# Software pipeline of the tensor-engine stream: one hardware loop for all groups, padded ends, gates moved onto evictions, block-diagonal output products

A Trainium2 kernel in Tile, reviewed for correctness before it was run.

## The reference

~~~python
import numpy as np
def setup_inputs():
    batch, heads, seq, dim = (8, 12, 1024, 64)
    return {'Q': np.random.randn(batch, heads, seq, dim).astype(np.float32), 'K': np.random.randn(batch, heads, seq, dim).astype(np.float32), 'V': np.random.randn(batch, heads, seq, dim).astype(np.float32), 'stride': 64}
def reference(Q: np.ndarray, K: np.ndarray, V: np.ndarray, stride: int) -> np.ndarray:
    batch, heads, seq, dim = Q.shape
    scale = 1.0 / np.sqrt(dim)
    result = np.zeros_like(V)
    for i in range(seq):
        attend_positions = np.arange(0, seq, stride)
        q = Q[:, :, i:i + 1, :].copy()
        k = K[:, :, attend_positions, :].copy()
        v = V[:, :, attend_positions, :].copy()
        scores = np.einsum('bhqd,bhkd->bhqk', q, k) * scale
        weights = np.exp(scores - np.max(scores, axis=-1, keepdims=True))
        weights = weights / (np.sum(weights, axis=-1, keepdims=True) + 1e-10)
        result[:, :, i, :] = np.einsum('bhqk,bhkd->bhqd', weights, v)[:, :, 0, :]
    return result.astype(np.float32)
import numpy as _np_drawn
_drawn = setup_inputs
def setup_inputs():
    _np_drawn.random.seed(228257001)
    return _drawn()
~~~

## The kernel before

This version passed the check below.

~~~python
import dataclasses
import math
from contextlib import ExitStack
import concourse.bass as bass
import concourse.tile as tile
from concourse import bass_utils, mybir
from concourse._compat import with_exitstack
FP32 = mybir.dt.float32
BF16 = mybir.dt.bfloat16
I16 = mybir.dt.int16
I32 = mybir.dt.int32
AF = mybir.ActivationFunctionType
ALU = mybir.AluOpType
def _ap_with(ap: bass.AP, new_ap, extra_offset: int = 0) -> bass.AP:
    return dataclasses.replace(
        ap, ap=[list(p) for p in new_ap], offset=ap.offset + extra_offset
    )
def _copy(nc, out: bass.AP, in_: bass.AP):
    sides = [
        mybir.BassSymbolicTensorAccessPattern(
            ap=side.ap, dtype=side.dtype, bass_ap=side,
            is_dma=True, for_custom_bir_dma=True,
        )
        for side in (in_, out)
    ]
    return nc.sync.add_instruction(
        mybir.InstDMACopy(
            name=nc.get_next_instruction_name(), engine=mybir.EngineType.SP,
            ins=sides[:1], outs=sides[1:], queue="qSPDynamicHW",
            mode="Copy",
        )
    )
class Program:
    ENGINES = ("PE", "DVE", "ACT", "POOL", "SP")
    def __init__(self, nc, tc):
        self.nc, self.tc, self.ops = nc, tc, []
        self.writer, self.readers = {}, {}
    def op(self, engine, fn, reads=(), writes=(), after=(), lane=None, gate=None, gates=(), looped=False, last=False):
        i = len(self.ops)
        deps, own = set(after), set()
        for k in reads:
            deps.add(self.writer.get(k))
            own.add(self.writer.get(k))
        for k in writes:
            deps.update(self.readers.get(k, ()))
            deps.add(self.writer.get(k))
            own.add(self.writer.get(k))
        deps.discard(None)
        for k in reads:
            self.readers.setdefault(k, []).append(i)
        for k in writes:
            self.writer[k], self.readers[k] = i, []
        self.ops.append(dict(
            engine=engine, fn=fn, lane=lane or engine, deps=deps, own=own,
            gate=gate, gates=gates, last=last, looped=looped,
        ))
        return i
    def plan(self):
        known = {e: {} for e in self.ENGINES}
        before = {e: {} for e in self.ENGINES}
        signals = set()
        carriers = {}
        for i, o in enumerate(self.ops):
            if o["gate"]:
                carriers.setdefault(o["gate"], []).append(i)
        def learn(e, d):
            for k, v in self.ops[d]["done"].items():
                known[e][k] = max(known[e].get(k, -1), v)
        for i, o in enumerate(self.ops):
            e, waits, gate_waits = o["engine"], [], list(o["gates"])
            for gate, n in o["gates"]:
                assert carriers[gate][n - 1] < i, (i, gate, n)
                learn(e, carriers[gate][n - 1])
            for d in sorted(o["deps"], reverse=True):
                p = self.ops[d]
                if p["lane"] == e and (e == "PE" or d not in o["own"]):
                    continue
                if known[e].get(p["lane"], -1) >= d:
                    continue
                assert not o["looped"], ("needs more gates", i, e, d, p["lane"])
                while d is not None and self.ops[d]["gate"]:
                    later = (j for j in range(d + 1, i) if self.ops[j]["lane"] == p["lane"])
                    d = next(later, None)
                if d is None:
                    raise AssertionError(("nothing behind the gate", i, e, p["gate"]))
                else:
                    waits.append(d)
                learn(e, d)
            o["waits"], o["gates"] = waits, gate_waits
            signals.update(waits)
            done = dict(known[e])
            if o["lane"] == e:
                for k, v in before[e].items():
                    done[k] = max(done.get(k, -1), v)
                before[e] = done
            done[o["lane"]] = i
            o["done"] = done
        counts = {}
        for i, o in enumerate(self.ops):
            transfer = o["lane"] != o["engine"]
            o["step"] = 16 if transfer else int(i in signals or o["engine"] == "PE" or o["last"])
            if o["gate"]:
                assert not transfer and i not in signals, (i, o)
                o["step"] = 0
            assert o["step"] or o["gate"] or not o["looped"], (i, o)
            if o["step"]:
                counts[o["lane"]] = counts.get(o["lane"], 0) + o["step"]
            o["count"] = counts.get(o["lane"], 0)
        return counts, list(carriers)
    def emit(self, loop, taken):
        nc = self.nc
        engines = {
            "PE": nc.tensor, "DVE": nc.vector, "ACT": nc.scalar,
            "POOL": nc.gpsimd, "SP": nc.sync,
        }
        counts, names = self.plan()
        sems = {lane: nc.alloc_semaphore(f"at_{lane}") for lane in counts}
        gates = {name: nc.alloc_semaphore(f"gate_{name}") for name in names}
        with self.tc.tile_critical(no_gpsimd_drain=True):
            for e in ("ACT", "DVE", "POOL"):
                engines[e].addr_align(128, max_nops=0)
            begun = False
            for o in self.ops:
                if o["looped"]:
                    if not begun:
                        loop(sems, gates)
                        begun = True
                    continue
                for gate, n in o["gates"]:
                    assert o["engine"] == "PE"
                    engines[o["engine"]].wait_ge(gates[gate], n - begun * taken.get(gate, 0))
                for d in o["waits"]:
                    p = self.ops[d]
                    engines[o["engine"]].wait_ge(sems[p["lane"]], p["count"])
                r = o["fn"]()
                if o["gate"]:
                    r.then_inc(gates[o["gate"]], 1)
                elif o["step"]:
                    r.then_inc(sems[o["lane"]], o["step"])
            nc.sync.wait_ge(sems["ACT"], counts["ACT"])
        stores = [(sems[lane], n) for lane, n in counts.items() if lane.startswith("out")]
        return stores, [*sems.values(), *gates.values()]
@with_exitstack
def kernel_body(
    ctx: ExitStack,
    tc: tile.TileContext,
    Q: bass.AP,
    K: bass.AP,
    V: bass.AP,
    stride: int,
    out: bass.AP,
):
    nc = tc.nc
    B, H, S, D = Q.shape
    NK = S // stride
    scale = 1.0 / math.sqrt(D)
    P = 128
    HG = 4
    NG = B * H // HG
    NC = NG // 2
    SD = S * D
    TURN = 2
    assert B * H == NG * HG and S == 1024 and D == 64 and NK == 16 and NG % TURN == 0
    QBUFS = 11
    OBUFS = 8
    RUN = 2
    sb = ctx.enter_context(tc.tile_pool(name="sb", bufs=1))
    ps = ctx.enter_context(tc.tile_pool(name="ps", bufs=1, space=bass.MemoryType.PSUM))
    edge = sb.tile([P, 32], FP32, name="edge")
    qn = [sb.tile([P, 32 * D], FP32, name=f"qn{i}") for i in range(QBUFS)]
    out_all = [sb.tile([P, RUN, 2, 16, D], FP32, name=f"out_sb{i}") for i in range(OBUFS // RUN)]
    out_sb = [out_all[i // RUN][:, i % RUN] for i in range(OBUFS)]
    k_raw = sb.tile([P, NC, D], FP32, name="k_raw")
    v_raw = sb.tile([P, NC, D], FP32, name="v_raw")
    qb = [sb.tile([P, 32 * D], BF16, name=f"qb{i}") for i in range(2)]
    qt = [sb.tile([P, 32 * D], BF16, name=f"qt{i}") for i in range(2)]
    k_bf = sb.tile([P, NC, D], BF16, name="k_bf")
    k_r = sb.tile([P, NC, D], BF16, name="k_r")
    v_bf = sb.tile([P, NC, D], BF16, name="v_bf")
    v_rep = sb.tile([P, NC, 2, D], BF16, name="v_rep")
    identity = sb.tile([P, P], BF16, name="identity")
    perm_v = sb.tile([P, 2, 2, 2, 2, NK], BF16, name="perm_v")
    s_sel = sb.tile([P, 4], BF16, name="s_sel")
    mask = sb.tile([P, 4, D], BF16, name="mask")
    k_t = sb.tile([P, NG, 2, 4 * NK], BF16, name="k_t")
    v_all = [sb.tile([P, 4, D], BF16, name=f"v_all{i}") for i in range(2)]
    top = [sb.tile([P, 32], FP32, name=f"top{i}") for i in range(2)]
    low = sb.tile([P, 32, NK], FP32, name="low")
    ex = [sb.tile([P, 32, NK], FP32, name=f"ex{i}") for i in range(2)]
    total = [sb.tile([P, 32], FP32, name=f"total{i}") for i in range(2)]
    rec = [sb.tile([P, 32], FP32, name=f"rec{i}") for i in range(2)]
    wt = [sb.tile([P, 32, NK], BF16, name=f"wt{i}") for i in range(2)]
    wb = [sb.tile([P, 8, D], BF16, name=f"wb{i}") for i in range(2)]
    sc_ps = [ps.tile([P, 512], FP32, name=f"sc{i}") for i in range(2)]
    tp_ps = [ps.tile([P, 8, D], BF16, name=f"tp{i}") for i in range(2)]
    o_ps = ps.tile([P, 4, 512], FP32, name="o")
    prog = Program(nc, tc)
    op = prog.op
    stored = {}
    def load(g):
        n = 32
        op("SP", lambda: _copy(
            nc, qn[g % QBUFS],
            _ap_with(Q, [[HG * SD // n, n], [1, HG * SD // n]], g * HG * SD),
        ), writes=[f"qn{g % QBUFS}{h}" for h in range(2)], lane=f"q{g % QBUFS}")
    kv_src = [[stride * D, P], [2 * HG * SD, NC], [1, D]]
    def load_rows(name, tile_, src, lane):
        op("SP", lambda: nc.sync.dma_start(tile_, _ap_with(src, kv_src)),
           writes=[name], lane=lane)
    load_rows("k_raw", k_raw, K, f"out{OBUFS - 2}")
    load(0)
    load_rows("v_raw", v_raw, V, f"out{OBUFS - 1}")
    for g in range(1, QBUFS):
        load(g)
    op("POOL", lambda: nc.gpsimd.memset(identity, 0.0), writes=["identity"])
    op("POOL", lambda: nc.gpsimd.affine_select(
        out=identity, in_=identity, compare_op=ALU.not_equal, fill=1.0, base=0,
        pattern=[[-1, P]], channel_multiplier=1,
    ), reads=["identity"], writes=["identity"])
    id_v = identity.rearrange("p (c b a k) -> p c b a k", c=2, b=2, a=2)
    for c in range(2):
        for a in range(2):
            op("POOL", lambda c=c, a=a: nc.gpsimd.tensor_copy(
                out=perm_v[:, c, a],
                in_=id_v[:, c, :, a].unsqueeze(1).to_broadcast([P, 2, 2, NK]),
            ), reads=["identity"], writes=[f"perm{c}{a}"])
    op("DVE", lambda: nc.vector.memset(k_t, 0.0),
       writes=[f"k_t{m}{c}{s}" for m in range(2) for c in range(2) for s in range(4)])
    op("DVE", lambda: nc.vector.tensor_reduce(
        out=s_sel, in_=identity.rearrange("p (h s k) -> p s h k", h=2, s=4),
        op=ALU.max, axis=mybir.AxisListType.XY,
    ), reads=["identity"], writes=["s_sel"])
    op("POOL", lambda: nc.gpsimd.tensor_copy(
        out=mask, in_=s_sel.unsqueeze(2).to_broadcast([P, 4, D])
    ), reads=["s_sel"], writes=["mask"])
    halves = (slice(0, 4), slice(4, NC))
    def key_rows(m):
        part = halves[m]
        op("ACT", lambda: nc.scalar.copy(k_bf[:, part], k_raw[:, part]),
           reads=["k_raw"], writes=[f"k_bf{m}"])
        op("DVE", lambda: nc.vector.transpose(
            k_r[:, part].rearrange("p n d -> p (n d)").bitcast(I32),
            k_bf[:, part].rearrange("p n d -> p (n d)").bitcast(I32),
        ), reads=[f"k_bf{m}"], writes=[f"k_r{m}"])
    def keys(m, c, h, engine):
        part = halves[m]
        src, dst = 32 * (2 * c + h // 2), 32 * h
        col = 32 * (h % 2) + NK * (h // 2)
        fn = {
            "DVE": nc.vector.tensor_copy, "POOL": nc.gpsimd.tensor_copy, "ACT": nc.scalar.copy,
        }[engine]
        op(engine, lambda: fn(
            k_t[dst : dst + 32, 2 * part.start + c : 2 * part.stop : 2, :, col : col + NK],
            k_r[src : src + 32, part].rearrange(
                "p n (a k f) -> p a n f k", a=2, f=2
            )[:, h % 2],
        ), reads=[f"k_r{m}"], writes=[f"k_t{m}{c}{h}"])
    def value_rows(n):
        rows = o_ps[:, 2 * n : 2 * n + 2, 0 : NC // 2 * D].rearrange("p c (n d) -> p c n d", d=D)
        def products():
            for c in range(2):
                r = nc.tensor.matmul(
                    rows[:, c], lhsT=perm_v[:, c].rearrange("p a i b k -> p (a i b k)"),
                    rhs=v_bf[:, 6 * n : 6 * n + 6], start=True, stop=True,
                )
            return r
        op("PE", products, reads=["v_bf"] + [f"perm{c}{a}" for c in range(2) for a in range(2)],
           writes=[f"o{n}"])
        op("ACT", lambda: nc.scalar.copy(
            v_rep[:, 6 * n : 6 * n + 6].rearrange("p n c d -> p c n d"), rows
        ), reads=[f"o{n}"], writes=[f"v_rep{n}"])
    def values(g):
        op("POOL", lambda: nc.gpsimd.tensor_tensor(
            out=v_all[g % 2], in0=mask,
            in1=v_rep[:, g // 2, g % 2].unsqueeze(1).to_broadcast([P, 4, D]), op=ALU.mult,
        ), reads=["mask", f"v_rep{g // 12}"], writes=[f"v{g % 2}"])
    half = 16 * D
    def cast(g, shared):
        q, b = qn[g % QBUFS], qb[g % 2]
        if shared:
            op("ACT", lambda: nc.scalar.copy(b[:, half:], q[:, half:]),
               reads=[f"qn{g % QBUFS}1"], writes=[f"qb{g % 2}1"])
            op("POOL", lambda: nc.gpsimd.tensor_copy(out=b[:, 0:half], in_=q[:, 0:half]),
               reads=[f"qn{g % QBUFS}0"], writes=[f"qb{g % 2}0"])
        else:
            op("POOL", lambda: nc.gpsimd.tensor_copy(out=b, in_=q),
               reads=[f"qn{g % QBUFS}{h}" for h in range(2)],
               writes=[f"qb{g % 2}{h}" for h in range(2)])
    def transpose(g):
        k_in = {0: "00", 1: "01", 8: "10", 9: "11"}.get(g)
        words = qt[g % 2].bitcast(I32)
        op("DVE", lambda: nc.vector.transpose(
            _ap_with(words, [words.ap[0], [1, 2], [D, 16], [2, 32]]), qb[g % 2].bitcast(I32),
        ), reads=[f"qb{g % 2}0", f"qb{g % 2}1"] + [f"k_t{k_in}{h}" for h in range(4) if k_in],
           writes=[f"qt{g % 2}"], gate="turned")
    def score_products(g, k):
        for i in range(8):
            for f in range(2):
                r = nc.tensor.matmul(
                    _ap_with(
                        sc_ps[g % 2], [sc_ps[g % 2].ap[0], [64, 2], [1, 32]],
                        extra_offset=128 * (i // 2) + 32 * (i % 2),
                    ),
                    lhsT=_ap_with(qt[g % 2], [qt[g % 2].ap[0], [2, P]], extra_offset=2 * P * i + f),
                    rhs=k_t[:, k, f], start=f == 0, stop=f == 1,
                )
        return r
    def scores(g, looped):
        op("PE", None if looped else lambda: score_products(g, g),
           reads=[f"qt{g % 2}"] + [f"k_t{int(g >= 8)}{g % 2}{h}" for h in range(4)],
           writes=[f"sc{g % 2}"], gates=[("turned", g + 1)], looped=looped)
    def largest(g):
        s = sc_ps[g % 2].rearrange("p (t k) -> p t k", k=NK)
        m = top[g % 2]
        op("DVE", lambda: nc.vector.tensor_reduce(
            out=m, in_=s, op=ALU.max, axis=mybir.AxisListType.X,
        ), reads=[f"sc{g % 2}"], writes=[f"top{g % 2}"])
        op("DVE", lambda: nc.vector.tensor_tensor(
            out=low, in0=s, in1=m.unsqueeze(2).to_broadcast([P, 32, NK]), op=ALU.subtract,
        ), reads=[f"sc{g % 2}", f"top{g % 2}"], writes=["low"])
    def raise_(g):
        op("ACT", lambda: nc.scalar.activation(
            out=ex[g % 2], in_=low, func=AF.Exp, bias=0.0, scale=scale,
        ), reads=["low"], writes=[f"ex{g % 2}"])
    def sums(g):
        op("DVE", lambda: nc.vector.tensor_reduce(
            out=total[g % 2], in_=ex[g % 2], op=ALU.add, axis=mybir.AxisListType.X,
        ), reads=[f"ex{g % 2}"], writes=[f"total{g % 2}"])
        op("DVE", lambda: nc.vector.reciprocal(rec[g % 2], total[g % 2]),
           reads=[f"total{g % 2}"], writes=[f"rec{g % 2}"])
    def weights(g):
        op("POOL", lambda: nc.gpsimd.tensor_tensor(
            out=wt[g % 2], in0=ex[g % 2],
            in1=rec[g % 2].unsqueeze(2).to_broadcast([P, 32, NK]), op=ALU.mult,
        ), reads=[f"ex{g % 2}", f"rec{g % 2}"], writes=[f"wt{g % 2}"], gate="weighted")
    def turn_products(g):
        for c in range(4):
            r = nc.tensor.transpose(
                tp_ps[g % 2][:, 2 * c : 2 * c + 2].rearrange("p a b -> p (a b)"),
                wt[g % 2][:, 8 * c : 8 * c + 8].rearrange("p t k -> p (t k)"), identity,
            )
        return r
    def turn(g, looped):
        op("PE", None if looped else lambda: turn_products(g),
           reads=[f"wt{g % 2}", "identity"], writes=[f"tp{g % 2}"], gates=[("weighted", g + 1)], looped=looped)
    def spread(g):
        op("ACT", lambda: nc.scalar.copy(wb[g % 2], tp_ps[g % 2]),
           reads=[f"tp{g % 2}"], writes=[f"wb{g % 2}"])
    def output_products(g, n):
        v = v_all[g % 2].rearrange("p s d -> p (s d)")
        for c in range(2 * n, 2 * n + 2):
            for u in range(2):
                for a in range(2):
                    rows = slice(64 * a, 64 * a + 64)
                    to = o_ps[rows]
                    r = nc.tensor.matmul(
                        _ap_with(
                            to, [to.ap[0], [128, 2], [256, 2], [1, D]],
                            extra_offset=512 * c + D * u,
                        ),
                        lhsT=wb[g % 2][rows, 2 * c + u], rhs=v[rows], start=True, stop=True,
                    )
        return r
    def outputs(g, n, looped):
        op("PE", None if looped else lambda: output_products(g, n),
           reads=[f"wb{g % 2}", f"v{g % 2}"], writes=[f"o{n}"],
           gates=[(f"free{n}", g + 1)], looped=looped)
    def free(g, n):
        op("ACT", lambda: nc.scalar.nop(),
           reads=[f"wb{g % 2}"] * (n == 0) + [f"out{(g - 1) % OBUFS}.{n}"] * (g > 0), gate=f"free{n}")
    def evict(g, n):
        to = out_sb[g % OBUFS].rearrange("p b (c x) d -> p c b (x d)", c=4)
        half = slice(2 * n, 2 * n + 2)
        op("ACT", lambda: nc.scalar.copy(
            to[:, half], o_ps[:, half].rearrange("p c (b x) -> p c b x", b=2)
        ), reads=[f"o{n}"], writes=[f"out{g % OBUFS}.{n}"],
           after=[stored[g - OBUFS]] if g >= OBUFS and not n else [], last=g == NG - 1 and n == 1)
    def send(g, n):
        o = out_sb[g % OBUFS]
        return _copy(
            nc,
            _ap_with(out, [[16 * D, P], [2 * SD, 2 * n], [1, 16 * D]], g * HG * SD),
            _ap_with(o, [o.ap[0], [1, 1], [1, 32 * n * D]]),
        )
    def store(g, n):
        both = range(g, g + n)
        sent = op("SP", lambda: send(g, n), lane=f"out{g % OBUFS}",
                  reads=[f"out{i % OBUFS}.{n}" for i in both for n in range(2)])
        stored.update((i, sent) for i in both)
    def first_keys(c):
        for h in range(4):
            keys(0, c, h, "DVE" if h >= 2 else "ACT")
    key_rows(0)
    key_rows(1)
    first_keys(0)
    cast(0, True)
    transpose(0)
    first_keys(1)
    scores(0, False)
    for h in range(4):
        keys(1, 0, h, "ACT")
    cast(1, True)
    largest(0)
    raise_(0)
    transpose(1)
    scores(1, False)
    op("ACT", lambda: nc.scalar.copy(v_bf, v_raw), reads=["v_raw"],
       writes=["v_bf"])
    cast(2, True)
    sums(0)
    weights(0)
    value_rows(0)
    values(0)
    value_rows(1)
    early = dict(
        cast=(0, 1, 2), transpose=(0, 1), scores=(0, 1), largest=(0,), raise_=(0,), sums=(0,),
        weights=(0,), values=(0,),
    )
    DEPTH = 4
    turns = (NG - DEPTH) // TURN
    ahead = 1
    def queue(g):
        for n in range(g + QBUFS + ahead if g else QBUFS, g + QBUFS + ahead + 1):
            if n < NG:
                load(n)
        first = g - g % RUN
        if g == NG - 2:
            store(g, 1)
        elif g == NG - 3 or g % RUN == RUN - 1 and g < NG - 1:
            store(first, g - first + 1)
    def at(i, stage, lag):
        g = i - lag
        looped = DEPTH <= i < DEPTH + turns * TURN
        if not 0 <= g < NG or g in early.get(stage, ()):
            return
        if stage == "keys":
            if 2 <= i <= 3:
                for h in range(2):
                    keys(1, 1, 2 * (i - 2) + h, "ACT")
        elif stage == "cast":
            cast(g, False)
        elif stage == "scores":
            scores(g, looped)
        elif stage == "turn":
            turn(g, looped)
        elif stage in ("outA", "outB"):
            outputs(g, int(stage[-1] == "B"), looped)
        elif stage in ("evA", "evB"):
            evict(g, int(stage[-1] == "B"))
        elif stage in ("frA", "frB"):
            free(g, int(stage[-1] == "B"))
        else:
            dict(transpose=transpose, sums=sums, weights=weights, largest=largest, spread=spread,
                 raise_=raise_, queue=queue, values=values)[stage](g)
    ORDER = "transpose0 keys0 cast-1 turn3 spread3 sums2 outA4 largest1 evA4 frA3 outB4 evB4 values3 scores0 queue4 raise_1 frB3 weights2".split()
    for i in range(1, NG + DEPTH):
        for step in ORDER:
            name = step.rstrip("-0123456789")
            at(i, name, int(step[len(name):]))
    def pe_stream(sems, gates):
        pe = nc.tensor
        done = sems["PE"]
        with pe.Fori(0, turns) as turn_:
            for j in range(TURN):
                pe.wait_ge(gates["weighted"], j + 2)
                turn_products(j + 1).then_inc(done, 1)
                for n in range(2):
                    pe.wait_ge(gates[f"free{n}"], j + 1)
                    output_products(j, n).then_inc(done, 1)
                pe.wait_ge(gates["turned"], j + 1 + DEPTH)
                score_products(j + DEPTH, turn_ * TURN + (j + DEPTH)).then_inc(done, 1)
            for name in ("turned", "weighted", "free0", "free1"):
                pe.sem_inc(gates[name], -TURN)
    taken = dict.fromkeys(("turned", "weighted", "free0", "free1"), turns * TURN)
    pending, sems = prog.emit(pe_stream, taken)
    with tc.tile_critical(sync_engine=mybir.EngineType.Pool, no_gpsimd_drain=True) as landed:
        for sem, n in pending:
            nc.gpsimd.wait_ge(sem, n)
        nc.clear_and_free_semaphores(sems)
    tc.no_sync_barrier()
    end = send(NG - 1, 1)
    tc.declare_no_dep(end.ins, landed, reason="waits for the older stores alone")
_INS = ['Q', 'K', 'V', 'stride']
_OUTS = [((8, 12, 1024, 64), 'float32')]
_NUMBERS = {'stride': 64}
def kernel(**inputs):
    import numpy as _np
    import concourse.bacc as _bacc
    import concourse.tile as _tile
    from concourse import mybir as _mybir
    from concourse.bass_utils import run_bass_kernel_spmd as _run
    nc = _bacc.Bacc("TRN2", target_bir_lowering=False, num_devices=1)
    arrays, args = {}, []
    for name in _INS:
        if name in _NUMBERS:
            args.append(_NUMBERS[name])
            continue
        a = _np.ascontiguousarray(inputs[name])
        if a.dtype.kind in "iu":
            a = a.astype(_np.int64)
        arrays[f"in_{name}_dram"] = a
        args.append(nc.dram_tensor(f"in_{name}_dram", a.shape, _mybir.dt.from_np(a.dtype), kind="ExternalInput").ap())
    for i, (shape, dtype) in enumerate(_OUTS):
        dt = _mybir.dt.from_np(_np.dtype(dtype))
        args.append(nc.dram_tensor(f"out_{i}_dram", shape, dt, kind="ExternalOutput").ap())
    with _tile.TileContext(nc) as tc:
        kernel_body(tc, *args)
    r = _run(nc, [arrays], core_ids=[0])
    got = tuple(r.results[0][f"out_{i}_dram"] for i in range(len(_OUTS)))
    return got[0]
~~~

## The change

The change puts the tensor engine's steady work in one 13-turn loop, with no unrolled head or tail after it. Padding groups run at both ends, fed by zeroed tiles, four spare `k_t` rows and no-ops that carry the missing gate counts. The `free` gates move from separate ScalarE no-ops onto the evictions. Each pair of 64-row output products becomes one 128-row product against a block-diagonal `wb`, and key preparation is no longer split into two parts.

~~~diff
--- before.py
+++ after.py
@@ -34,9 +34,9 @@
     ENGINES = ("PE", "DVE", "ACT", "POOL", "SP")
     def __init__(self, nc, tc):
         self.nc, self.tc, self.ops = nc, tc, []
         self.writer, self.readers = {}, {}
-    def op(self, engine, fn, reads=(), writes=(), after=(), lane=None, gate=None, gates=(), looped=False, last=False):
+    def op(self, engine, fn, reads=(), writes=(), after=(), lane=None, gate=None, gates=(), times=1, looped=False, last=False):
         i = len(self.ops)
         deps, own = set(after), set()
         for k in reads:
             deps.add(self.writer.get(k))
@@ -51,9 +51,9 @@
         for k in writes:
             self.writer[k], self.readers[k] = i, []
         self.ops.append(dict(
             engine=engine, fn=fn, lane=lane or engine, deps=deps, own=own,
-            gate=gate, gates=gates, last=last, looped=looped,
+            gate=gate, gates=gates, times=times, last=last, looped=looped,
         ))
         return i
     def plan(self):
         known = {e: {} for e in self.ENGINES}
@@ -61,9 +61,9 @@
         signals = set()
         carriers = {}
         for i, o in enumerate(self.ops):
             if o["gate"]:
-                carriers.setdefault(o["gate"], []).append(i)
+                carriers.setdefault(o["gate"], []).extend([i] * o["times"])
         def learn(e, d):
             for k, v in self.ops[d]["done"].items():
                 known[e][k] = max(known[e].get(k, -1), v)
         for i, o in enumerate(self.ops):
@@ -106,9 +106,9 @@
             if o["step"]:
                 counts[o["lane"]] = counts.get(o["lane"], 0) + o["step"]
             o["count"] = counts.get(o["lane"], 0)
         return counts, list(carriers)
-    def emit(self, loop, taken):
+    def emit(self, loop):
         nc = self.nc
         engines = {
             "PE": nc.tensor, "DVE": nc.vector, "ACT": nc.scalar,
             "POOL": nc.gpsimd, "SP": nc.sync,
@@ -126,16 +126,16 @@
                         loop(sems, gates)
                         begun = True
                     continue
                 for gate, n in o["gates"]:
-                    assert o["engine"] == "PE"
-                    engines[o["engine"]].wait_ge(gates[gate], n - begun * taken.get(gate, 0))
+                    assert o["engine"] == "PE" and not begun
+                    engines[o["engine"]].wait_ge(gates[gate], n)
                 for d in o["waits"]:
                     p = self.ops[d]
                     engines[o["engine"]].wait_ge(sems[p["lane"]], p["count"])
                 r = o["fn"]()
                 if o["gate"]:
-                    r.then_inc(gates[o["gate"]], 1)
+                    r.then_inc(gates[o["gate"]], o["times"])
                 elif o["step"]:
                     r.then_inc(sems[o["lane"]], o["step"])
             nc.sync.wait_ge(sems["ACT"], counts["ACT"])
         stores = [(sems[lane], n) for lane, n in counts.items() if lane.startswith("out")]
@@ -181,17 +181,18 @@
     identity = sb.tile([P, P], BF16, name="identity")
     perm_v = sb.tile([P, 2, 2, 2, 2, NK], BF16, name="perm_v")
     s_sel = sb.tile([P, 4], BF16, name="s_sel")
     mask = sb.tile([P, 4, D], BF16, name="mask")
-    k_t = sb.tile([P, NG, 2, 4 * NK], BF16, name="k_t")
+    k_t = sb.tile([P, NG + 4, 2, 4 * NK], BF16, name="k_t")
     v_all = [sb.tile([P, 4, D], BF16, name=f"v_all{i}") for i in range(2)]
     top = [sb.tile([P, 32], FP32, name=f"top{i}") for i in range(2)]
     low = sb.tile([P, 32, NK], FP32, name="low")
     ex = [sb.tile([P, 32, NK], FP32, name=f"ex{i}") for i in range(2)]
     total = [sb.tile([P, 32], FP32, name=f"total{i}") for i in range(2)]
     rec = [sb.tile([P, 32], FP32, name=f"rec{i}") for i in range(2)]
     wt = [sb.tile([P, 32, NK], BF16, name=f"wt{i}") for i in range(2)]
-    wb = [sb.tile([P, 8, D], BF16, name=f"wb{i}") for i in range(2)]
+    wb_all = sb.tile([P, 2, 8, P], BF16, name="wb_all")
+    wb = [wb_all[:, i] for i in range(2)]
     sc_ps = [ps.tile([P, 512], FP32, name=f"sc{i}") for i in range(2)]
     tp_ps = [ps.tile([P, 8, D], BF16, name=f"tp{i}") for i in range(2)]
     o_ps = ps.tile([P, 4, 512], FP32, name="o")
     prog = Program(nc, tc)
@@ -224,38 +225,35 @@
                 out=perm_v[:, c, a],
                 in_=id_v[:, c, :, a].unsqueeze(1).to_broadcast([P, 2, 2, NK]),
             ), reads=["identity"], writes=[f"perm{c}{a}"])
     op("DVE", lambda: nc.vector.memset(k_t, 0.0),
-       writes=[f"k_t{m}{c}{s}" for m in range(2) for c in range(2) for s in range(4)])
+       writes=[f"k_t{c}{s}" for c in range(2) for s in range(4)])
+    op("POOL", lambda: nc.gpsimd.memset(v_all[1], 0.0), writes=["v1"])
     op("DVE", lambda: nc.vector.tensor_reduce(
         out=s_sel, in_=identity.rearrange("p (h s k) -> p s h k", h=2, s=4),
         op=ALU.max, axis=mybir.AxisListType.XY,
     ), reads=["identity"], writes=["s_sel"])
     op("POOL", lambda: nc.gpsimd.tensor_copy(
         out=mask, in_=s_sel.unsqueeze(2).to_broadcast([P, 4, D])
     ), reads=["s_sel"], writes=["mask"])
-    halves = (slice(0, 4), slice(4, NC))
-    def key_rows(m):
-        part = halves[m]
-        op("ACT", lambda: nc.scalar.copy(k_bf[:, part], k_raw[:, part]),
-           reads=["k_raw"], writes=[f"k_bf{m}"])
+    op("DVE", lambda: nc.vector.memset(wb_all, 0.0),
+       writes=[f"wb{i}{a}" for i in range(2) for a in range(2)])
+    def key_rows():
+        op("ACT", lambda: nc.scalar.copy(k_bf, k_raw), reads=["k_raw"], writes=["k_bf"])
         op("DVE", lambda: nc.vector.transpose(
-            k_r[:, part].rearrange("p n d -> p (n d)").bitcast(I32),
-            k_bf[:, part].rearrange("p n d -> p (n d)").bitcast(I32),
-        ), reads=[f"k_bf{m}"], writes=[f"k_r{m}"])
-    def keys(m, c, h, engine):
-        part = halves[m]
+            k_r.rearrange("p n d -> p (n d)").bitcast(I32),
+            k_bf.rearrange("p n d -> p (n d)").bitcast(I32),
+        ), reads=["k_bf"], writes=["k_r"])
+    def keys(c, h, engine):
         src, dst = 32 * (2 * c + h // 2), 32 * h
         col = 32 * (h % 2) + NK * (h // 2)
-        fn = {
-            "DVE": nc.vector.tensor_copy, "POOL": nc.gpsimd.tensor_copy, "ACT": nc.scalar.copy,
-        }[engine]
+        fn = {"DVE": nc.vector.tensor_copy, "ACT": nc.scalar.copy}[engine]
         op(engine, lambda: fn(
-            k_t[dst : dst + 32, 2 * part.start + c : 2 * part.stop : 2, :, col : col + NK],
-            k_r[src : src + 32, part].rearrange(
+            k_t[dst : dst + 32, c : NG : 2, :, col : col + NK],
+            k_r[src : src + 32].rearrange(
                 "p n (a k f) -> p a n f k", a=2, f=2
             )[:, h % 2],
-        ), reads=[f"k_r{m}"], writes=[f"k_t{m}{c}{h}"])
+        ), reads=["k_r"], writes=[f"k_t{c}{h}"])
     def value_rows(n):
         rows = o_ps[:, 2 * n : 2 * n + 2, 0 : NC // 2 * D].rearrange("p c (n d) -> p c n d", d=D)
         def products():
             for c in range(2):
@@ -286,10 +284,14 @@
             op("POOL", lambda: nc.gpsimd.tensor_copy(out=b, in_=q),
                reads=[f"qn{g % QBUFS}{h}" for h in range(2)],
                writes=[f"qb{g % 2}{h}" for h in range(2)])
     def transpose(g):
-        k_in = {0: "00", 1: "01", 8: "10", 9: "11"}.get(g)
+        k_in = {0: "0", 1: "1"}.get(g)
         words = qt[g % 2].bitcast(I32)
+        if g >= NG:
+            op("DVE", lambda: nc.vector.nop(), reads=["low"], gate="turned",
+               times=1 if g == NG else 3)
+            return
         op("DVE", lambda: nc.vector.transpose(
             _ap_with(words, [words.ap[0], [1, 2], [D, 16], [2, 32]]), qb[g % 2].bitcast(I32),
         ), reads=[f"qb{g % 2}0", f"qb{g % 2}1"] + [f"k_t{k_in}{h}" for h in range(4) if k_in],
            writes=[f"qt{g % 2}"], gate="turned")
@@ -306,9 +308,9 @@
                 )
         return r
     def scores(g, looped):
         op("PE", None if looped else lambda: score_products(g, g),
-           reads=[f"qt{g % 2}"] + [f"k_t{int(g >= 8)}{g % 2}{h}" for h in range(4)],
+           reads=[f"qt{g % 2}"] + [f"k_t{g % 2}{h}" for h in range(4)],
            writes=[f"sc{g % 2}"], gates=[("turned", g + 1)], looped=looped)
     def largest(g):
         s = sc_ps[g % 2].rearrange("p (t k) -> p t k", k=NK)
         m = top[g % 2]
@@ -328,8 +330,11 @@
         ), reads=[f"ex{g % 2}"], writes=[f"total{g % 2}"])
         op("DVE", lambda: nc.vector.reciprocal(rec[g % 2], total[g % 2]),
            reads=[f"total{g % 2}"], writes=[f"rec{g % 2}"])
     def weights(g):
+        if g >= NG:
+            op("POOL", lambda: nc.gpsimd.nop(), gate="weighted", times=2)
+            return
         op("POOL", lambda: nc.gpsimd.tensor_tensor(
             out=wt[g % 2], in0=ex[g % 2],
             in1=rec[g % 2].unsqueeze(2).to_broadcast([P, 32, NK]), op=ALU.mult,
         ), reads=[f"ex{g % 2}", f"rec{g % 2}"], writes=[f"wt{g % 2}"], gate="weighted")
@@ -341,41 +346,43 @@
             )
         return r
     def turn(g, looped):
         op("PE", None if looped else lambda: turn_products(g),
-           reads=[f"wt{g % 2}", "identity"], writes=[f"tp{g % 2}"], gates=[("weighted", g + 1)], looped=looped)
+           reads=[f"wt{g % 2}", "identity"], writes=[f"tp{g % 2}{a}" for a in range(2)], gates=[("weighted", g + 1)], looped=looped)
     def spread(g):
-        op("ACT", lambda: nc.scalar.copy(wb[g % 2], tp_ps[g % 2]),
-           reads=[f"tp{g % 2}"], writes=[f"wb{g % 2}"])
+        for a in range(2):
+            rows = slice(64 * a, 64 * a + 64)
+            op("ACT", lambda rows=rows: nc.scalar.copy(wb[g % 2][rows, :, rows], tp_ps[g % 2][rows]),
+               reads=[f"tp{g % 2}{a}"], writes=[f"wb{g % 2}{a}"])
     def output_products(g, n):
-        v = v_all[g % 2].rearrange("p s d -> p (s d)")
         for c in range(2 * n, 2 * n + 2):
             for u in range(2):
-                for a in range(2):
-                    rows = slice(64 * a, 64 * a + 64)
-                    to = o_ps[rows]
-                    r = nc.tensor.matmul(
-                        _ap_with(
-                            to, [to.ap[0], [128, 2], [256, 2], [1, D]],
-                            extra_offset=512 * c + D * u,
-                        ),
-                        lhsT=wb[g % 2][rows, 2 * c + u], rhs=v[rows], start=True, stop=True,
-                    )
+                r = nc.tensor.matmul(
+                    _ap_with(
+                        o_ps, [o_ps.ap[0], [128, 2], [256, 2], [1, D]],
+                        extra_offset=512 * c + D * u,
+                    ),
+                    lhsT=wb[g % 2][:, 2 * c + u],
+                    rhs=v_all[g % 2].rearrange("p s d -> p (s d)"), start=True, stop=True,
+                )
         return r
-    def outputs(g, n, looped):
-        op("PE", None if looped else lambda: output_products(g, n),
-           reads=[f"wb{g % 2}", f"v{g % 2}"], writes=[f"o{n}"],
-           gates=[(f"free{n}", g + 1)], looped=looped)
-    def free(g, n):
-        op("ACT", lambda: nc.scalar.nop(),
-           reads=[f"wb{g % 2}"] * (n == 0) + [f"out{(g - 1) % OBUFS}.{n}"] * (g > 0), gate=f"free{n}")
+    def outputs(g, n):
+        op("PE", None, reads=[f"wb{g % 2}0", f"wb{g % 2}1", f"v{g % 2}"], writes=[f"o{n}"],
+           gates=[(f"free{n}", g + 2)], looped=True)
     def evict(g, n):
         to = out_sb[g % OBUFS].rearrange("p b (c x) d -> p c b (x d)", c=4)
         half = slice(2 * n, 2 * n + 2)
+        plain = g >= NG - 1 - 2 * n
+        ready = [f"wb{(g + 1) % 2}0", f"wb{(g + 1) % 2}1"] * (n == 0)
         op("ACT", lambda: nc.scalar.copy(
             to[:, half], o_ps[:, half].rearrange("p c (b x) -> p c b x", b=2)
-        ), reads=[f"o{n}"], writes=[f"out{g % OBUFS}.{n}"],
-           after=[stored[g - OBUFS]] if g >= OBUFS and not n else [], last=g == NG - 1 and n == 1)
+        ), reads=[f"o{n}"] + ready, writes=[f"out{g % OBUFS}.{n}"],
+           after=[stored[g - OBUFS]] if g >= OBUFS and not n else [],
+           gate=None if plain else f"free{n}", last=g == NG - 1 and n == 1)
+        if plain:
+            free([f"out{g % OBUFS}.{n}"], n)
+    def free(reads, n):
+        op("ACT", lambda: nc.scalar.nop(), reads=reads, gate=f"free{n}")
     def send(g, n):
         o = out_sb[g % OBUFS]
         return _copy(
             nc,
@@ -386,39 +393,38 @@
         both = range(g, g + n)
         sent = op("SP", lambda: send(g, n), lane=f"out{g % OBUFS}",
                   reads=[f"out{i % OBUFS}.{n}" for i in both for n in range(2)])
         stored.update((i, sent) for i in both)
-    def first_keys(c):
-        for h in range(4):
-            keys(0, c, h, "DVE" if h >= 2 else "ACT")
-    key_rows(0)
-    key_rows(1)
-    first_keys(0)
+    key_rows()
+    for h in range(4):
+        keys(0, h, "DVE" if h >= 2 else "ACT")
     cast(0, True)
     transpose(0)
-    first_keys(1)
+    for h in range(4):
+        keys(1, h, "ACT")
     scores(0, False)
-    for h in range(4):
-        keys(1, 0, h, "ACT")
     cast(1, True)
     largest(0)
     raise_(0)
     transpose(1)
     scores(1, False)
-    op("ACT", lambda: nc.scalar.copy(v_bf, v_raw), reads=["v_raw"],
-       writes=["v_bf"])
+    op("ACT", lambda: nc.scalar.copy(v_bf, v_raw), reads=["v_raw"], writes=["v_bf"])
     cast(2, True)
     sums(0)
     weights(0)
     value_rows(0)
     values(0)
     value_rows(1)
+    for n in range(2):
+        free([f"v_rep{n}"], n)
+        if n:
+            free([], n)
     early = dict(
         cast=(0, 1, 2), transpose=(0, 1), scores=(0, 1), largest=(0,), raise_=(0,), sums=(0,),
         weights=(0,), values=(0,),
     )
     DEPTH = 4
-    turns = (NG - DEPTH) // TURN
+    turns = (NG + 2) // TURN
     ahead = 1
     def queue(g):
         for n in range(g + QBUFS + ahead if g else QBUFS, g + QBUFS + ahead + 1):
             if n < NG:
@@ -429,51 +435,51 @@
         elif g == NG - 3 or g % RUN == RUN - 1 and g < NG - 1:
             store(first, g - first + 1)
     def at(i, stage, lag):
         g = i - lag
-        looped = DEPTH <= i < DEPTH + turns * TURN
-        if not 0 <= g < NG or g in early.get(stage, ()):
+        if g in early.get(stage, ()):
             return
-        if stage == "keys":
-            if 2 <= i <= 3:
-                for h in range(2):
-                    keys(1, 1, 2 * (i - 2) + h, "ACT")
-        elif stage == "cast":
+        if stage == "transpose" and 0 <= g < NG + 2:
+            transpose(g)
+        elif stage == "scores" and 0 <= g < NG + 4:
+            scores(g, True)
+        elif stage == "weights" and 0 <= g <= NG:
+            weights(g)
+        elif stage == "turn" and 0 <= g < NG + 2:
+            turn(g, True)
+        elif stage in ("outA", "outB") and -1 <= g < NG + 1:
+            outputs(g, int(stage == "outB"))
+        elif stage == "spread" and 0 <= g < NG:
+            spread(g)
+            if g == 0:
+                free(["wb00", "wb01"], 0)
+        elif stage in ("evA", "evB") and 0 <= g < NG:
+            evict(g, int(stage == "evB"))
+        elif stage == "cast" and 0 <= g < NG:
             cast(g, False)
-        elif stage == "scores":
-            scores(g, looped)
-        elif stage == "turn":
-            turn(g, looped)
-        elif stage in ("outA", "outB"):
-            outputs(g, int(stage[-1] == "B"), looped)
-        elif stage in ("evA", "evB"):
-            evict(g, int(stage[-1] == "B"))
-        elif stage in ("frA", "frB"):
-            free(g, int(stage[-1] == "B"))
-        else:
-            dict(transpose=transpose, sums=sums, weights=weights, largest=largest, spread=spread,
-                 raise_=raise_, queue=queue, values=values)[stage](g)
-    ORDER = "transpose0 keys0 cast-1 turn3 spread3 sums2 outA4 largest1 evA4 frA3 outB4 evB4 values3 scores0 queue4 raise_1 frB3 weights2".split()
-    for i in range(1, NG + DEPTH):
+        elif 0 <= g < NG and stage in stages:
+            stages[stage](g)
+    stages = dict(sums=sums, largest=largest, raise_=raise_, queue=queue, values=values)
+    ORDER = "transpose0 cast-1 turn3 spread3 sums2 outA4 largest1 evA4 outB4 evB4 values3 scores0 weights2 raise_1 queue4".split()
+    for i in range(1, NG + 5):
         for step in ORDER:
             name = step.rstrip("-0123456789")
             at(i, name, int(step[len(name):]))
     def pe_stream(sems, gates):
         pe = nc.tensor
         done = sems["PE"]
         with pe.Fori(0, turns) as turn_:
             for j in range(TURN):
-                pe.wait_ge(gates["weighted"], j + 2)
-                turn_products(j + 1).then_inc(done, 1)
+                pe.wait_ge(gates["turned"], j + 3)
+                score_products(j, turn_ * TURN + (j + 2)).then_inc(done, 1)
+                pe.wait_ge(gates["weighted"], j + 1)
+                turn_products(j).then_inc(done, 1)
                 for n in range(2):
                     pe.wait_ge(gates[f"free{n}"], j + 1)
-                    output_products(j, n).then_inc(done, 1)
-                pe.wait_ge(gates["turned"], j + 1 + DEPTH)
-                score_products(j + DEPTH, turn_ * TURN + (j + DEPTH)).then_inc(done, 1)
+                    output_products(j + 1, n).then_inc(done, 1)
             for name in ("turned", "weighted", "free0", "free1"):
                 pe.sem_inc(gates[name], -TURN)
-    taken = dict.fromkeys(("turned", "weighted", "free0", "free1"), turns * TURN)
-    pending, sems = prog.emit(pe_stream, taken)
+    pending, sems = prog.emit(pe_stream)
     with tc.tile_critical(sync_engine=mybir.EngineType.Pool, no_gpsimd_drain=True) as landed:
         for sem, n in pending:
             nc.gpsimd.wait_ge(sem, n)
         nc.clear_and_free_semaphores(sems)
~~~

## The check

The check is the build for the chip, then a run in the instruction-level simulator with its race detector on. The run must end, and the outputs must be finite and agree with the reference within bounds. The ways it can end:

A. it passes
B. a data race: two accesses to the same memory (SBUF, PSUM or DRAM) that nothing orders, a PSUM bank conflict among them
C. a semaphore race: a wait that different increments can meet, or an increment or clear that is not ordered with a wait and can change what the wait sees
D. deadlock or hang: instructions wait on each other for ever, whether the build finds the cycle, the simulator stops, or the run times out
E. NaN or inf turns up in an output or on the way
F. wrong values: finite, but they differ from the reference by more than the check allows
G. a read of memory that was never written or still holds another tile's data, or an access out of bounds
H. the build refuses the kernel: no space, an operand or instruction that the hardware rules do not allow, or a check of the builder such as low-precision accumulation
I. the chip stops the program with an error

## The review, before the run

**Loop order against planned counts.** There are 13 turns of two trips, each running S(2t+j+2), T(2t+j), OA and OB(2t+j-1). The planner's PE order is S2, T0, OA-1, OB-1, S3, and so on to S27, T25, OA24, OB24. The two orders agree, so `done` counts match `p["count"]`. Buffer parities also match.

**Gate totals.** All four gates balance:
- `turned`: the last wait needs 28; the supply is 24 + 1 + 3.
- `weighted`: needs 26; the supply is 24 + 2.
- `free0`: needs 26; the supply is 1 + 1 + 24.
- `free1`: needs 26; the supply is 2 + 24.

Every planned wait points to an earlier op, so no cycle appears.

**Planner assertions.**
- Looped outputs learn about `wb` from `ready` in `evict`, and about `o{n}` from the previous eviction.
- `tp` reuse is covered because evict(g-3,0) follows spread(g-2).
- Stores find `raise_` behind a gated eviction through g=20; `plain` handles 21 to 23.

**Indices and initial data.**
- The largest `k_t` index is 27 of 28 rows, and all rows are zeroed.
- O(-1) reads `wb[1]` and `v_all[1]`, both memset.
- The off-diagonal halves of `wb_all` stay zero, so the 128-row product equals the two old 64-row products.
- Output columns end at 511 in one bank.

**Space.** SBUF comes to about 208,640 bytes per partition, against roughly 212,992 usable. PSUM still takes eight banks.

**PSUM reuse by padding groups.**
- S24 and S25 overwrite score banks only after the VectorE no-op has waited on `low`, so largest(22) and largest(23) have finished.
- O24 waits on no-ops that themselves wait on the last evictions.

**No-op gates.** The Trainium skill's PSUM page says a no-op runs on the sequencer, so its increment does not show that earlier engine instructions finished.
- VectorE: `reads=["low"]` supplies the wait.
- ScalarE: the `free` no-ops read `v_rep`, `wb` or `out`. The bare `free([], n)` follows one that waited.
- GpSimd: `op("POOL", lambda: nc.gpsimd.nop(), gate="weighted", times=2)` has no reads and so no wait.

**Least trusted place: that GpSimd no-op.** At i=25 GpSimd issues weights(23). At i=26 it issues values(23), which writes `v_all[1]`, then the no-op.
- values(23) carries no increment, since no later op waits on it.
- O23 runs at i=27 and reads `v_all[1]`. Its only link to GpSimd is T24's wait for 25 `weighted` counts, which the no-op supplies.
- The planner accepts this because `done` takes in `before[e]` for every op, treating the no-op as a completion behind all earlier GpSimd work. Earlier groups were safe because a real weights(g+1) followed values(g).
- Neither the `free` chain nor the PE count includes values(23).

The same no-op adds two while weights(23) may still be running. The only wait between them is the one for O21. T23's wait for 24 counts could then be met by 23 + 2, and T23 could read `wt[1]` during its rewrite. This could also be reported as a semaphore race.

The result depends on whether the checker gives a no-op the completion of earlier engine work. The code elsewhere pays explicit waits before no-ops, which suggests it does not.

**Smaller doubts.**
- S27, T25, OA24 and OB24 are not covered by SP's wait on ACT's last count. The semaphore clear relies on the critical section's exit covering PE.
- `then_inc` by 2 or 3 on a no-op is new here. The existing `sem_inc` by -2 suggests that arbitrary amounts are allowed.

**Numerics.** The softmax arithmetic is unchanged. Padding groups multiply finite data and their results are never evicted.

Chances: A 31%, B 42%, C 16%, D 3%, E 1%, F 2%, G 1%, H 3%, I 1%.

Forecast: B.

## The result

The version failed with a semaphore race.

~~~text
SemaphoreRace: PE (I-308) waits for semaphore $121 gate_weighted >= 2, which can be met by Pool (I-959) (incremented it to 2) and also by Pool (I-975) (incremented it to 4): on hardware the wait may pass after either.
~~~

## The repair

A later version passed the same check. Against the failing version:

~~~diff
--- before.py
+++ after.py
@@ -288,8 +288,8 @@
         k_in = {0: "0", 1: "1"}.get(g)
         words = qt[g % 2].bitcast(I32)
         if g >= NG:
-            op("DVE", lambda: nc.vector.nop(), reads=["low"], gate="turned",
-               times=1 if g == NG else 3)
+            op("DVE", lambda: nc.vector.memset(qt[g % 2][:, 0:2], 0.0), reads=["low"], writes=[f"qt{g % 2}"],
+               gate="turned")
             return
         op("DVE", lambda: nc.vector.transpose(
             _ap_with(words, [words.ap[0], [1, 2], [D, 16], [2, 32]]), qb[g % 2].bitcast(I32),
@@ -332,7 +332,7 @@
            reads=[f"total{g % 2}"], writes=[f"rec{g % 2}"])
     def weights(g):
         if g >= NG:
-            op("POOL", lambda: nc.gpsimd.nop(), gate="weighted", times=2)
+            op("POOL", lambda: nc.gpsimd.memset(wt[g % 2][:, 0:1, 0:2], 0.0), writes=[f"wt{g % 2}"], gate="weighted")
             return
         op("POOL", lambda: nc.gpsimd.tensor_tensor(
             out=wt[g % 2], in0=ex[g % 2],
@@ -416,8 +416,6 @@
     value_rows(1)
     for n in range(2):
         free([f"v_rep{n}"], n)
-        if n:
-            free([], n)
     early = dict(
         cast=(0, 1, 2), transpose=(0, 1), scores=(0, 1), largest=(0,), raise_=(0,), sums=(0,),
         weights=(0,), values=(0,),
@@ -438,11 +436,11 @@
         g = i - lag
         if g in early.get(stage, ()):
             return
-        if stage == "transpose" and 0 <= g < NG + 2:
+        if stage == "transpose" and 0 <= g < NG + 4:
             transpose(g)
         elif stage == "scores" and 0 <= g < NG + 4:
             scores(g, True)
-        elif stage == "weights" and 0 <= g <= NG:
+        elif stage == "weights" and 0 <= g < NG + 2:
             weights(g)
         elif stage == "turn" and 0 <= g < NG + 2:
             turn(g, True)
@@ -450,8 +448,9 @@
             outputs(g, int(stage == "outB"))
         elif stage == "spread" and 0 <= g < NG:
             spread(g)
-            if g == 0:
-                free(["wb00", "wb01"], 0)
+        elif stage in ("evA", "evB") and g == -1:
+            n = int(stage == "evB")
+            free([f"o{n}"] + ["wb00", "wb01"] * (1 - n), n)
         elif stage in ("evA", "evB") and 0 <= g < NG:
             evict(g, int(stage == "evB"))
         elif stage == "cast" and 0 <= g < NG:
~~~

## Which parts matter

Each of these was run through the same check:

- the repair without its part at lines 291 to 292 (from `op("DVE", lambda: nc.vector.nop(), reads=["low"], gate="turned",`) of the failing version: passed the check
- only the part of the repair at lines 291 to 292 (from `op("DVE", lambda: nc.vector.nop(), reads=["low"], gate="turned",`) of the failing version: was refused by the build ("IndexError: list index out of range /   line 513, in kernel: kernel_body(tc, *args) /   line 481, in kernel_body: pending, sems = prog.emit(pe_stream)")
- only the part of the repair at lines 335 to 335 (from `op("POOL", lambda: nc.gpsimd.nop(), gate="weighted", times=2)`) of the failing version: was refused by the build ("IndexError: list index out of range /   line 513, in kernel: kernel_body(tc, *args) /   line 481, in kernel_body: pending, sems = prog.emit(pe_stream)")
- only the part of the repair at lines 419 to 420 (from `if n:`) of the failing version: was refused by the build ("AssertionError: (90, 'free1', 2) /   line 511, in kernel: kernel_body(tc, *args) /   line 479, in kernel_body: pending, sems = prog.emit(pe_stream)")
- only the part of the repair at lines 453 to 454 (from `if g == 0:`) of the failing version: was refused by the build ("AssertionError: ('needs more gates', 92, 'PE', 77, 'ACT') /   line 514, in kernel: kernel_body(tc, *args) /   line 482, in kernel_body: pending, sems = prog.emit(pe_stream)")
- the repair without its part at lines 419 to 420 (from `if n:`) of the failing version: was refused by the build ("AssertionError: ('needs more gates', 92, 'PE', 77, 'ACT') /   line 514, in kernel: kernel_body(tc, *args) /   line 482, in kernel_body: pending, sems = prog.emit(pe_stream)")

## Why

**The fault.** The line is `op("POOL", lambda: nc.gpsimd.nop(), gate="weighted", times=2)`. It names no reads or writes, so the planner gives it no wait. It adds two counts to a gate whose last real count comes from weights(23).

**The arithmetic.** The PE loop waits for `weighted` at `j + 1` and subtracts `TURN` at each turn's end. After turns 0 to 10, 22 counts are gone. In turn 11, weights(22) makes 1, weights(23) makes 2 and the no-op makes 4. These are the tool's "incremented it to 2" and "incremented it to 4". So I-308 with `>= 2` is T23's wait (j = 1), I-959 is weights(23) and I-975 is the no-op.

**Why either can meet it.** On Pool the order is weights(23) at i=25, values(23) at i=26, then the no-op. values(23) waits for O21, which precedes T23 on PE, and nothing there waits for weights(23) to complete. If the no-op's increment lands first, the gate reads 1 + 2 = 3 and T23 passes. T23 then reads `wt[1]` while weights(23) may still be writing it.

**Why the planner accepted it.** For T23 `plan` looks up `carriers[gate][n - 1]`, which is weights(23), and does not ask whether a later carrier could supply that count first. It also sets `done[o["lane"]] = i` for every op, and so counts the no-op as completion of all earlier GpSimd work, which is how O23's read of `v_all[1]` was accepted.

**What removes it.** The no-op becomes a one-count `memset` of `wt[g % 2]`, and the `weights` range grows to `g < NG + 2`, so two memsets supply the two counts.
- Each memset is an engine instruction behind weights(23) and values(23), like the ordinary weights(g+1) behind weights(g), which the passing first version already relied on.
- The second also waits for T23, through `writes=[f"wt{g % 2}"]`.

This is a cure, because the count now stands for finished engine work. It also closes the dependence of O23 on values(23) through T24's wait. No run reported that second hazard.

Line 335 alone was refused with an IndexError. That fits the count: one memset gives 25 entries, while T25 asks for the 26th. The range line was not run by itself.

**What is unrelated.** The VectorE no-ops at lines 291 to 292 are not at fault: the repair without that part passed. In that run they still added 1 and then 3 at a time (the repair's wider `transpose` range makes four of them). They differ from the Pool no-op by `reads=["low"]`, which orders them behind completed VectorE work. So neither a no-op nor a step above one is refused as such. The missing order is what counts.

**What stays open.**
- The `free` parts at 419 to 420 and 453 to 454 belong together: each alone was refused by the planner, and the repair without the first was refused too.
- The two runs that leave both of them out, lines 291 to 292 alone and line 335 alone, were refused by the build with an IndexError, so whether they were needed is not settled. The message names only `gate_weighted`.
- Making the no-op wait for Pool work, for example with `reads=["wt1", "v1"]`, should also order it (not run).

## On a chip

It could do harm: the Trainium skill's PSUM page says the sequencer passes a no-op once earlier instructions are dispatched, not completed, so T23 could transpose stale or half-written weights and group 23 would come out wrong. O23 could likewise read `v_all[1]` too early. Whether the timing would ever open that window is not shown.

## The review in hindsight

The review named the cause and chose another letter. It picked out the GpSimd no-op, saw that it has no wait, and wrote "T23's wait for 24 counts could then be met by 23 + 2". In the loop's subtracted units that is the wait and the no-op of the tool's message.

The step that went wrong is the ranking. It put the `v_all[1]` read by O23 first and added "This could also be reported as a semaphore race" as an afterthought, giving C 16% against 42% for B. A wait that two unordered increments can meet is option C by definition, so the review's own sentence pointed there. In PE order T23's wait also precedes T24's wait and O23, so the gate is the earlier place to fail.

Its closing of the other no-ops held where a run tested it. The VectorE no-ops, with their `reads=["low"]`, passed in the repair without lines 291 to 292. Its doubt about `then_inc` by more than one was answered in the same run.

## What to carry to other kernels

When a padding no-op stands in for real work on a counting gate, check that it waits for the completion of the last real increment. Program order behind an engine instruction is not enough, because the Trainium skill's PSUM page says a no-op's increment can fire while earlier work is in flight. Write out the gate's value around the last real count and the padding count: if the padding can reach the threshold without the last real count, the wait has two possible causes. A no-op ordered by a wait passed here even with a step of three.
